# A change to a kernel

A Trainium2 kernel in Tile for eight cores. Each change is traced through the code before it is run; then its result is given, and at the end why.

## The inputs

From the reference program:

~~~python
D_MODEL = 2048
BATCH = 1
SEQ = 512
DEPTH = 1
HEAD_DIM = 128
ROPE_THETA = 10000.0
BLOCK = 128
A_PATTERNS = ((128, 1), (512, 4), (2048, 16))
A_HEADS_PER_GROUP = 4
A_GROUPS = len(A_PATTERNS)
A_HEADS = A_HEADS_PER_GROUP * A_GROUPS
A_QKV = A_HEADS * HEAD_DIM
A_OUT = A_HEADS_PER_GROUP * HEAD_DIM
B_Q_HEADS = 8
B_KV_HEADS = 2
B_GROUP = B_Q_HEADS // B_KV_HEADS
B_WINDOW = 128
B_Q = B_Q_HEADS * HEAD_DIM
B_KV = B_KV_HEADS * HEAD_DIM
IN_COLS = 3 * A_QKV + B_Q + 2 * B_KV + 2 * D_MODEL
PEER_HEADS = 8
PEER_QDIM = 256
PEER_HALF = PEER_QDIM // 2
N_KEYS = 128
N_EXPERTS = N_KEYS * N_KEYS
PEER_TOPK = 16
PEER_CHUNK = 128
PLE_DIM = 256
LN_EPS = 1e-5
DN_ALPHA = (2 * DEPTH) ** 0.25
DN_BETA = (8 * DEPTH) ** -0.25
kernel_name = "hybrid_dilated_swa_peer_deepnorm"
_drawn_inputs = setup_float32
def setup_float32(seed: int = 0) -> dict:
    key = jax.random.key(0)
    ks = jax.random.split(key, 18)
    f = jnp.float32
    def nrm(k, shape, scale):
        return jax.random.normal(k, shape, f) * scale
    return {
        "x": nrm(ks[0], (BATCH, SEQ, D_MODEL), 1.0),
        "p": nrm(ks[1], (DEPTH, BATCH, SEQ, PLE_DIM), 1.0),
        "w_in": nrm(ks[2], (DEPTH, D_MODEL, IN_COLS), D_MODEL ** -0.5),
        "sinks": nrm(ks[3], (DEPTH, B_Q_HEADS), 0.5),
        "w_branch_a": nrm(ks[4], (DEPTH, A_OUT, D_MODEL), A_OUT ** -0.5),
        "w_branch_b": nrm(ks[5], (DEPTH, B_Q, D_MODEL), B_Q ** -0.5),
        "w_out": nrm(ks[6], (DEPTH, D_MODEL, D_MODEL), DN_BETA * D_MODEL ** -0.5),
        "ln1_g": 1.0 + nrm(ks[7], (DEPTH, D_MODEL), 0.02),
        "ln1_b": nrm(ks[8], (DEPTH, D_MODEL), 0.02),
        "peer_wq": nrm(ks[9], (DEPTH, D_MODEL, PEER_HEADS * PEER_QDIM), D_MODEL ** -0.5),
        "peer_subkeys": nrm(ks[10], (DEPTH, PEER_HEADS, 2, N_KEYS, PEER_HALF), PEER_HALF ** -0.5),
        "peer_u": nrm(ks[11], (DEPTH, N_EXPERTS, D_MODEL), D_MODEL ** -0.5),
        "peer_v": nrm(ks[12], (DEPTH, N_EXPERTS, D_MODEL), DN_BETA * PEER_HEADS ** -0.5),
        "ple_gate": nrm(ks[13], (DEPTH, D_MODEL, D_MODEL), D_MODEL ** -0.5),
        "ple_proj": nrm(ks[14], (DEPTH, PLE_DIM, D_MODEL), DN_BETA * PLE_DIM ** -0.5),
        "ln2_g": 1.0 + nrm(ks[15], (DEPTH, D_MODEL), 0.02),
        "ln2_b": nrm(ks[16], (DEPTH, D_MODEL), 0.02),
    }
def setup_float32(seed=0):
    import zlib
    import numpy as np
    out = dict(_drawn_inputs(seed))
    spreads = {}
    factors = {'sinks': 8.0, 'ln2_g': 2.748, 'ln2_b': 2.901}
    for name, (base, spread) in spreads.items():
        noise = np.random.default_rng([zlib.crc32(name.encode()), seed]).standard_normal(out[name].shape)
        drawn = base * np.exp(spread * noise) if base else spread * noise
        out[name] = __import__('jax').numpy.asarray(drawn.astype(out[name].dtype))
    for name, factor in factors.items():
        out[name] = (out[name] * factor).astype(out[name].dtype)
    return out
def setup_inputs():
    return {k: jnp.asarray(v).astype(jnp.bfloat16) for k, v in setup_float32(0).items()}
~~~

## The kernel

This version passes the check below. Parts that the changes do not touch are left out, as marked.

~~~python
import numpy as np
import concourse.bass as bass
import concourse.tile as tile
from concourse import mybir
from concourse.kernels.custom_comms import mesh
BF = mybir.dt.bfloat16
F32 = mybir.dt.float32
U32 = mybir.dt.uint32
ALU = mybir.AluOpType
ACTF = mybir.ActivationFunctionType
AX = mybir.AxisListType
RG = [list(range(8))]
ALPHA = float(2.0 ** 0.25)
SCALE = float(128.0 ** -0.5)
NEG = -1e30
ALL = ("core_a", "core_b", "hbm")
def input_shard_spec():
    return {
        "sinks": (None, ALL),
        "w_branch_a": (None, None, ALL),
        "w_branch_b": (None, None, ALL),
        "w_out": (None, ALL, None),
# ... lines 23 to 29 left out
def _tables():
# ... lines 31 to 41 left out
        def g0(rel):
            d = (2 * i + p)[:, None] - (128 * rel + 2 * (blk % 64) + np.where(blk < 64, p, 1 - p))[None, :]
            return (d >= 0) & (d <= 128)
# ... lines 45 to 54 left out
    iota = np.tile(np.arange(128, dtype=np.float32)[None, :], (128, 1))
# ... lines 56 to 59 left out
def kernel(tc, ins, outs):
# ... lines 61 to 73 left out
    slot = pid // 2
# ... lines 75 to 77 left out
    with ExitStack() as es:
        cst = es.enter_context(tc.tile_pool(name="cst", bufs=1))
        blk = es.enter_context(tc.tile_pool(name="blk", bufs=22))
        b8 = es.enter_context(tc.tile_pool(name="b8", bufs=6))
        wk = es.enter_context(tc.tile_pool(name="wk", bufs=2))
        dr = es.enter_context(tc.tile_pool(name="dr", bufs=1, space=bass.MemoryType.DRAM))
        ps = es.enter_context(tc.tile_pool(name="ps", bufs=2, space=bass.MemoryType.PSUM))
        flip = [0]
        def evac(out, in_, scale=None, act=False):
            flip[0] += 1
            if act or flip[0] % 2:
                if scale is None:
                    nc.scalar.copy(out, in_)
                else:
                    nc.scalar.mul(out, in_, scale)
            else:
                if scale is None:
                    nc.vector.tensor_copy(out, in_)
                else:
                    nc.vector.tensor_scalar(out, in_, scale, None, ALU.mult)
        def mm():
            return ps.tile([128, 512], F32, name="mm", tag="mm", bufs=4)
        def aux():
            return ps.tile([128, 512], F32, name="aux", tag="aux", bufs=2)
        def auxt():
            return ps.tile([128, 8, 128], BF, name="auxt", tag="aux", bufs=2)
        def utr():
            return ps.tile([128, 8, 128], BF, name="utr", tag="utr", bufs=2)
        def b4(shape, dt, name):
            return blk.tile(shape, dt, name=name, tag="blk")
        def t8(shape, dt, name):
            return b8.tile(shape, dt, name=name, tag="b8")
        def sm2(shape, dt, name):
            return wk.tile(shape, dt, name=name, tag="t2", bufs=6)
        turn = [0]
        def stream():
            turn[0] += 1
            return f"s{turn[0] % 4}"
        def a2a(out, in_, pattern=None):
            mesh.tile_mesh_alltoall_device(tc, out, in_, pattern, replica_groups=RG, stream=stream())
        def ag(out, in_):
            mesh.tile_mesh_allgather_device(tc, out, in_, "R p f -> S p R f", replica_groups=RG, stream=stream())
        with tc.manual_schedule(engines={mybir.EngineType.PE}):
            clock = [0.0]
            later = []
            def after(delay, cost, fn):
                later.append((clock[0] + delay, len(later), cost, fn))
            def due(limit):
                while True:
                    ready = [e for e in later if e is not None and e[0] <= limit]
                    if not ready:
                        return
                    e = min(ready, key=lambda z: (z[0], z[1]))
                    later[e[1]] = None
                    clock[0] = max(clock[0], e[0]) + e[2]
                    e[3]()
            def pe(cost, fn, arrive=0.0):
                due(max(clock[0], arrive))
                clock[0] = max(clock[0], arrive)
                fn()
                clock[0] += cost
            fillers = []
            def hold(dst, src):
                nc.vector.tensor_copy(dst, src)
            def fill():
                while any(e is not None for e in later):
                    nxt = min(e[0] for e in later if e is not None)
                    if nxt <= clock[0] or not fillers:
                        due(max(nxt, clock[0]))
                    else:
                        cost, fn = fillers.pop(0)
                        fn()
                        clock[0] += cost
            def pairs(ap):
                return ap.bitcast(F32)
            cc = cst.tile([128, 512], BF, name="cc")
# ... lines 154 to 157 left out
            def load_quad(h):
                t = b4([128, 4, 512], BF, "wqd")
                nc.sync.dma_start(out=t[:], in_=v[:, h * 4:(h + 1) * 4, :])
                wqd.append(t)
            for tb in range(4):
                t = b4([128, 2048], BF, "xr")
                nc.sync.dma_start(out=t[:], in_=x_d[tb * 128:(tb + 1) * 128, :])
                xr.append(t)
# ... lines 166 to 169 left out
            def load_mat(col):
                t = b4([128, 16, 128], BF, "wm")
                nc.sync.dma_start(out=t[:], in_=w_d[:, bass.ds(col, 128)].rearrange("(k p) c -> p k c", p=128))
                return t
            def load_rows(dram, src=None):
                res = []
                v = dram.rearrange("(a c i s) n -> a i c s n", a=4, c=8, s=2)
                for h in range(2):
                    t = b4([128, 8, 256], BF, "wrows")
                    if src is not None:
                        hold(t[0:1, 0, 0:1], src)
                    for a in range(4):
                        nc.sync.dma_start(out=t[a * 32:(a + 1) * 32].rearrange("p (c s) n -> p c s n", s=2), in_=v[a][:, h * 4:(h + 1) * 4])
                    res.append(t)
                return lambda k, c: res[k // 8][:, k % 8, c * 128:(c + 1) * 128]
            def load_pair(dram, src=None):
                res = []
                v = dram.rearrange("(k p) c -> p k c", p=128)
                for h in range(2):
                    t = b4([128, 8, 256], BF, "wpair")
                    if src is not None:
                        hold(t[0:1, 0, 0:1], src)
                    nc.sync.dma_start(out=t[:], in_=v[:, h * 8:(h + 1) * 8, :])
                    res.append(t)
                return lambda k, c: res[k // 8][:, k % 8, c * 128:(c + 1) * 128]
            w_sn = load_mat(4096 + pid * 128 + kvh * 1024)
            load_quad(3)
            rp = b4([128, 2, 1024], BF, "rp")
            nc.sync.dma_start(out=rp[:, :, 0:512], in_=rope_d[:, :, :].rearrange("a p t -> p a t"))
            nc.sync.dma_start(out=rp[:, :, 512:768], in_=rope_d[:, :, bass.ds(par * 256, 256)].rearrange("a p t -> p a t"))
            nc.sync.dma_start(out=rp[:, :, 768:1024], in_=rope_d[:, :, bass.ds(256 - par * 256, 256)].rearrange("a p t -> p a t"))
            w_qB = load_mat(4608 + pid * 128)
            mb = cst.tile([128, 256], BF, name="mb")
            nc.sync.dma_start(out=mb[:], in_=mb_d[:, :])
            snk_b = cst.tile([128, 1], BF, name="snk_b")
            nc.sync.dma_start(out=snk_b[:], in_=ins["sinks"][0:1, :].to_broadcast([128, 1]))
            ma = b4([128, 1408], BF, "ma")
            nc.sync.dma_start(out=ma[:], in_=ma_d[bass.ds(par, 1), :, :].rearrange("a p t -> p (a t)"))
            snk = cst.tile([128, 2], F32, name="snk")
            xo = b4([128, 2, 512], BF, "xo")
            xv = x_d.rearrange("(q b j e) (a f) -> q e a j b f", q=4, b=2, e=2, a=4)
            for a in range(4):
# ... lines 212 to 214 left out
            def x_block(tb):
                for h in range(2):
                    t = utr() if h else auxt()
                    for k in range(8):
                        nc.tensor.transpose(t[:, k, :], xr[tb][:, (h * 8 + k) * 128:(h * 8 + k + 1) * 128], ident)
                    ov = xT[h][:].rearrange("p k (a m) -> p k a m", a=2)[:, :, :, tb * 64:(tb + 1) * 64]
                    evac(ov, t[:].rearrange("p k (m a) -> p k a m", a=2))
            def xall(k):
                return xT[k // 8][:, k % 8, :]
            uts, urs, wqs = [], [], []
            hT = [None, None]
            def u_fetch(src=None):
                if len(urs) < 16:
                    ec = len(urs)
                    ur = b4([128, 4, 512], BF, "ur")
                    if src is not None:
                        hold(ur[0:1, 0, 0:1], src)
                    v = ins["peer_u"][0][ec * 128:(ec + 1) * 128, :].rearrange("(b j) (a f) -> a j b f", b=4, a=4)
                    for a in range(4):
                        nc.sync.dma_start(out=ur[a * 32:(a + 1) * 32], in_=v[a])
                    urs.append(ur)
            def u_load():
                ec = len(uts)
                ut = b4([128, 8, 128, 2], BF, "ut")
                uts.append(ut)
                nc.vector.transpose(pairs(ut[:].rearrange("p c e s -> p (c e s)")).rearrange("p (c b j) -> p c b j", c=8, b=4),
                                    pairs(urs[ec][:].rearrange("p b f -> p (b f)")).rearrange("p (b c i) -> p c b i", b=4, c=8))
                u_fetch()
            wo = []
            lnt = b4([128, 512], BF, "lnt")
            nc.gpsimd.memset(lnt[:], 0.0)
            for n, nm in enumerate(("ln1_g", "ln1_b")):
                for a in range(4):
                    nc.sync.dma_start(out=lnt[a * 32 + n:a * 32 + n + 1, :], in_=ins[nm][0:1, a * 512:(a + 1) * 512])
            lng = cst.tile([8, 2, 256], BF, name="lng")
            for n, nm in enumerate(("ln2_g", "ln2_b")):
                nc.sync.dma_start(out=lng[:, n, :], in_=ins[nm][0].rearrange("(d f) -> d f", d=8))
            sel = cst.tile([8, 128], BF, name="sel")
            nc.sync.dma_start(out=sel[:], in_=sel_d[:, :])
            tok = cst.tile([128, 128], F32, name="tok")
            nc.sync.dma_start(out=tok[:], in_=tok_d[:, :])
            wba = b4([128, 4, 256], BF, "wba")
            nc.sync.dma_start(out=wba[:], in_=ins["w_branch_a"][0].rearrange("(k p) c -> p k c", p=128))
            wbb = b4([128, 8, 256], BF, "wbb")
            nc.sync.dma_start(out=wbb[:], in_=ins["w_branch_b"][0].rearrange("(k p) c -> p k c", p=128))
            for k in range(2):
                t = b4([128, 2048], BF, "wo")
                nc.sync.dma_start(out=t[:], in_=ins["w_out"][0][k * 128:(k + 1) * 128, :])
                wo.append(t)
            wop = []
            def permute_wo():
                for k in range(2):
                    t = b4([128, 16, 128], BF, "wop")
                    for e in range(2):
                        nc.gpsimd.tensor_scalar(t[:].rearrange("p (c s) (a i) -> p s c a i", s=2, a=4)[:, e],
                                                wo[k][:].rearrange("p (a c i s) -> p s c a i", a=4, c=8, s=2)[:, e], 0.5, None, ALU.mult)
                    wop.append(t)
            wbr = [wba, wbb]
# ... lines 273 to 277 left out
            def quad_cols(t, tb):
                return t.rearrange("p (a b m) -> p b a m", a=2, b=4)[:, tb]
            def quad_first(tb):
                for j in range(4):
                    if tb == 0:
                        quads[j] = mm()
                    for k in range(4):
                        nc.tensor.matmul(quad_cols(quads[j][:], tb), wqd[0][:, k, j * 128:(j + 1) * 128], quad_cols(xall(k), tb), start=tb == 0 and k == 0, stop=False)
            def quad(j, part):
                q = quads[j]
                for k in range(part * 4, part * 4 + 4):
                    nc.tensor.matmul(q[:], wqd[k // 4][:, k % 4, j * 128:(j + 1) * 128], xall(k), start=False, stop=k == 15)
                if part < 3:
                    return
                nc.scalar.copy(zs[:, 2 * j, :], q[:])
                nc.vector.tensor_copy(zs[:, 2 * j + 1, 0:256], q[:, 256:512])
                nc.vector.tensor_copy(zs[:, 2 * j + 1, 256:512], q[:, 0:256])
            def single(w, dst, q):
                def part(p):
                    for k in range(p * 4, p * 4 + 4):
                        nc.tensor.matmul(q[:], w[:, k, :], xall(k), start=k == 0, stop=k == 15)
                    if p == 3:
                        nc.scalar.copy(dst, q[:])
                for p in range(4):
                    pe(1.05, lambda: part(p))
            zq = cst.tile([128, 512], BF, name="zq")
# ... lines 304 to 308 left out
            def quad_parts(part):
                for j in range(4):
                    pe(1.05, lambda: quad(j, part))
            quad_parts(1)
            quad_parts(2)
            def blocks(ap):
                return ap.rearrange("p (b a m) -> p a b m", b=4, a=2)
            def halves(ap):
                return ap.rearrange("p (a b m) -> p a b m", a=2, b=4)
            def roped(src, tab, dst, in_blocks):
                n, w = src.shape[1], src.shape[2]
                a = wk.tile([128, 2, 768], BF, name="ra", tag="ra")
                for e in range(2):
                    nc.vector.tensor_tensor(a[:, e, 0:n * w].rearrange("p (n w) -> p n w", n=n), src,
                                            tab[:, e:e + 1, :].to_broadcast([128, n, w]), ALU.mult)
                def second():
                    for c0 in range(0, n * w, 512):
                        m = min(512, n * w - c0)
                        r = aux()
                        nc.tensor.matmul(r[:, 0:m], ident, a[:, 0, c0:c0 + m], start=True, stop=False)
                        nc.tensor.matmul(r[:, 0:m], swap, a[:, 1, c0:c0 + m], start=False, stop=True)
                        if in_blocks:
                            nc.scalar.copy(blocks(dst), halves(r[:]))
                        else:
                            nc.scalar.copy(dst[:, c0:c0 + m], r[:, 0:m])
                after(1.3, n * w * 0.001, second)
            def tokens_major(src, n, o):
                t = utr()
                for b in range(n):
                    nc.tensor.transpose(t[:, b, :], src[:, b * 128:(b + 1) * 128], ident)
                nc.scalar.copy(o[:], t[:, 0:n, :])
            tab_t, tab_o, tab_ox = rp[:, :, 0:512], rp[:, :, 512:768], rp[:, :, 512:1024]
            qB = cst.tile([128, 512], BF, name="qB")
            kB = cst.tile([128, 512], BF, name="kB")
            vB = cst.tile([128, 4, 128], BF, name="vB")
            qAt = cst.tile([128, 768], BF, name="qAt")
            kA0 = cst.tile([128, 512], BF, name="kA0")
            kA12 = cst.tile([128, 512], BF, name="kA12")
            vA0 = cst.tile([128, 4, 128], BF, name="vA0")
            vA1 = cst.tile([128, 2, 128], BF, name="vA1")
            vA2 = cst.tile([128, 2, 128], BF, name="vA2")
            zf = zrn[:].rearrange("p r t -> p (r t)")
            def consume_a():
                roped(zr[:, 3:4, :], tab_ox, kA0[:], True)
                roped(zr[:, 0:3, 0:256], tab_o, qAt[:], False)
                roped(zr[:, 4:6, 0:256], tab_o, kA12[:], False)
# ... lines 355 to 358 left out
                nc.vector.tensor_copy(blocks(v_[:]), halves(zr[:, 6, :]))
                after(1.5, 0.3, lambda: tokens_major(v_[:], 4, vA0))
                after(0.5, 0.15, lambda: tokens_major(zr[:, 7, 0:256], 2, vA1))
                permute_wo()
                join("a")
            def consume_b():
                kz = sm2([128, 512], BF, "kz")
                nc.vector.tensor_copy(kz[:], zf[:, bass.ds(2048 + kvh * 512, 512)])
                roped(kz[:].unsqueeze(1), tab_t, kB[:], True)
                v_ = sm2([128, 512], BF, "v_")
                vz = sm2([128, 512], BF, "vz")
                nc.vector.tensor_copy(vz[:], zf[:, bass.ds(3072 + kvh * 512, 512)])
                nc.vector.tensor_copy(blocks(v_[:]), halves(vz[:]))
                after(2.5, 0.3, lambda: tokens_major(v_[:], 4, vB))
                v2 = sm2([128, 256], BF, "v2")
                nc.vector.tensor_copy(v2[:], zf[:, bass.ds(pid * 256, 256)])
                after(2.5, 0.15, lambda: tokens_major(v2[:], 2, vA2))
                join("b")
            def consume_q():
                roped(zq[:].unsqueeze(1), tab_t, qB[:], True)
                join("q")
            def nat(t, b):
                return t[:, b * 128:(b + 1) * 128]
            def attend(kind, pieces, mask, init, dst, done=None):
                n = len(pieces)
                w = n * 128
                sm = wk.tile([128, 896], F32, name="sm", tag="w4", bufs=3)
                mx = wk.tile([128, 5], F32, name="mx", tag="mx", bufs=6)
                for c0 in range(0, n, 4):
                    s = mm()
                    m1 = min(n, c0 + 4)
                    for m in range(c0, m1):
                        nc.tensor.matmul(s[:, (m - c0) * 128:(m - c0 + 1) * 128], pieces[m][0], pieces[m][1], start=True, stop=True)
                    last = m1 == n
                    sl = slice(c0 * 128, m1 * 128)
                    nc.vector.tensor_tensor_reduce(sm[:, sl], s[:, 0:(m1 - c0) * 128], mask[:, sl], 1.0, init if c0 == 0 else mx[:, 4:5],
                                                   ALU.add, ALU.max, mx[:, 0:1] if last else mx[:, 4:5])
                nc.vector.tensor_scalar(mx[:, 1:2], mx[:, 0:1], -SCALE, None, ALU.mult)
                pb = sm2([128, 896], BF, "pb")
                nc.scalar.activation(pb[:, 0:w], sm[:, 0:w], ACTF.Exp, bias=mx[:, 1:2], scale=SCALE, accum_out=mx[:, 2:3])
                if kind == "b":
                    nc.scalar.activation(mx[:, 3:4], snk[:, 1:2], ACTF.Exp, bias=mx[:, 1:2])
                    nc.vector.tensor_tensor(mx[:, 2:3], mx[:, 2:3], mx[:, 3:4], ALU.add)
                nc.vector.reciprocal(mx[:, 2:3], mx[:, 2:3])
                def second():
                    t = utr()
                    for m in range(n):
                        nc.tensor.transpose(t[:, m, :], pb[:, m * 128:(m + 1) * 128], ident)
                    pt = sm2([128, 7, 128], BF, "pt")
                    evac(pt[:, 0:n, :], t[:, 0:n, :])
                    def third():
                        o = aux()
                        for m in range(n):
                            nc.tensor.matmul(o[:, 0:128], pt[:, m, :], pieces[m][2], start=m == 0, stop=m == n - 1)
                        ob = wk.tile([128, 128], BF, name="ob", tag="ob", bufs=3)
                        nc.vector.tensor_scalar(ob[:], o[:, 0:128], mx[:, 2:3], None, ALU.mult)
                        def fourth():
                            t2 = auxt()
                            nc.tensor.transpose(t2[:, 0, :], ob[:], ident)
                            nc.scalar.copy(dst, t2[:, 0, :] if kind == "a" else t2[:, 0, :].rearrange("p (a m) -> p a m", a=2))
                            if done is not None:
                                done()
                        after(0.6 + n * 0.07, 0.07, fourth)
                    after(0.6 + n * 0.18, n * 0.07, third)
                after(1.2 + n * 0.35, n * 0.07, second)
            osA = cst.tile([128, 256], BF, name="osA")
            osB = cst.tile([128, 512], BF, name="osB")
            orA = b4([128, 8, 256], BF, "orA")
            orB = t8([128, 8, 512], BF, "orB")
            ob_v = osB[:].rearrange("p (a m) -> p a m", a=2)
            left = [4, 2]
            def done_b():
                left[0] -= 1
                if left[0] == 0:
                    ag(orB[:], osB[:])
            def done_a():
                left[1] -= 1
                if left[1] == 0:
                    ag(orA[:], osA[:])
                    after(3.0, 0.0, lambda: None)
            def attend_b(b):
                pcs = [(nat(qB, b), nat(kB, kb), vB[:, kb, :]) for kb in ((b - 1, b) if b else (0,))]
                attend("b", pcs, mb[:, (0 if b else 128):256], snk[:, 0:1], ob_v[:, :, b * 64:(b + 1) * 64],
                       done_b)
            def attend_a(u):
                sl = slice(u * 128, (u + 1) * 128)
                pcs = [(qAt[:, sl], nat(kA0, kb), vA0[:, kb, :]) for kb in ((1, 2, 3) if u else (0, 1))]
                for g in (1, 2):
                    for kb in range(u + 1):
                        qo, ko = g * 256, (g - 1) * 256
                        pcs.append((qAt[:, qo + u * 128:qo + (u + 1) * 128], kA12[:, ko + kb * 128:ko + (kb + 1) * 128], (vA1 if g == 1 else vA2)[:, kb, :]))
                attend("a", pcs, ma[:, 512:1408] if u else ma[:, 0:512], -3e38, osA[:, sl],
                       done_a)
            joined = []
            def join(kind):
                joined.append(kind)
                if "a" in joined and "b" in joined and len(joined) == 2 or kind != "q" and len(joined) == 3:
                    after(2.6, 0.4, lambda: attend_a(1))
                    after(3.4, 0.4, lambda: attend_a(0))
                if len(joined) == 3:
                    for b in range(4):
                        after(4.0 + 1.2 * b, 0.3, lambda b=b: attend_b(b))
            single(w_sn, zsn[:], aux())
            ag(zrn[:], zsn[:])
            after(4.6, 0.0, consume_b)
            quad_parts(3)
            a2a(zr[:], zs[:])
            after(4.4, 0.0, consume_a)
            single(w_qB, zq[:], mm())
            after(0.8, 0.0, consume_q)
            nc.vector.tensor_scalar(snk[:, 0:1], snk_b[:], 1.0 / SCALE, None, ALU.mult)
            nc.vector.tensor_copy(snk[:, 1:2], snk_b[:])
            iot = cst.tile([128, 128, 8], BF, name="iot")
            nc.vector.tensor_copy(iot[:], iota.unsqueeze(2).to_broadcast([128, 128, 8]))
            iota8 = iot[:]
            sg = b4([128, 4, 2, 256], BF, "sg")
            def gate(h, n, c):
                st = [0]
                q = []
                def part():
                    if st[0] == 0:
                        q.append(mm())
                    for k in range(st[0], st[0] + 8):
                        nc.tensor.matmul(q[0][:, 0:256], gw[n](k, c), xall(k).rearrange("p (r t) -> p r t", r=8)[:, :, h * 32:(h + 1) * 32], start=k == 0, stop=k == 15)
                    st[0] += 8
                    if st[0] == 16:
                        if h == 1 and n == 1:
                            u_load()
                        nc.scalar.activation(sg[:, n * 2 + c, h, :], q[0][:, 0:256], ACTF.Tanh, scale=0.5)
                return part
            for h in range(2):
                for n in range(2):
                    for c in range(2):
                        part = gate(h, n, c)
                        for _ in range(2):
                            if h == 0:
                                pe(1.05, part)
                            else:
                                fillers.append((1.05, part))
            sk = wk.tile([128, 2, 128], BF, name="sk", tag="m1")
            nc.sync.dma_start(out=sk[:], in_=ins["peer_subkeys"][0][0].rearrange("c n d -> n c d"))
            pr = wk.tile([128, 4, 256], BF, name="pr", tag="w4", bufs=3)
            nc.sync.dma_start(out=pr[:], in_=ins["p"][0][0].rearrange("(b t) c -> t b c", t=128))
            skT = cst.tile([128, 2, 128], BF, name="skT")
            pT = cst.tile([128, 2, 512], BF, name="pT")
            xm = cst.tile([128, 16, 64], BF, name="xm")
            lnp = cst.tile([128, 2, 16], F32, name="lnp")
            def tables():
                xf = wk.tile([128, 8, 64, 2], BF, name="xf", tag="ra")
# ... lines 508 to 510 left out
                lnf = wk.tile([128, 8, 32, 2], BF, name="lnf", tag="mg")
# ... lines 512 to 518 left out
            def p_table():
                t = utr()
                for tb in range(4):
                    for h in range(2):
                        nc.tensor.transpose(t[:, h * 4 + tb, :], pr[:, tb, h * 128:(h + 1) * 128], ident)
                for c in range(2):
                    for a in range(2):
                        nc.vector.tensor_copy(pT[:, c, :].rearrange("p (h a r t) -> p a r h t", h=2, a=2, r=4)[:, a],
                                              t[:, c * 4:(c + 1) * 4, :].rearrange("p r (h t a) -> p a r h t", h=2, a=2)[:, a])
            fillers.append((0.15, tables))
            fillers.append((0.6, p_table))
            def layer_norm(y, n, gi, dst, cont, then=None):
                cat = wk.tile([128, 16, 2, n], BF, name="cat", tag="cat", bufs=1)
                nc.vector.tensor_copy(cat[:, :, 0, :], y)
                warm = wk.tile([128, 1], F32, name="warm", tag="warm")
                nc.scalar.activation(warm[:], y[:, 0, 0:1], ACTF.Sqrt, scale=0.0)
                nc.scalar.activation(cat[:, :, 1, :], y, ACTF.Square)
                def stats():
                    st = aux()
                    for c in range(16):
                        nc.tensor.matmul(st[:, 0:2 * n], ones, cat[:, c, :, :], start=c == 0, stop=c == 15)
                    mu, e2 = st[:, 0:n], st[:, n:2 * n]
                    mv = wk.tile([128, 3, n], F32, name="mv", tag="mv")
                    nc.vector.tensor_copy(mv[:, 2, :], mu)
                    nc.vector.tensor_tensor(mv[:, 0, :], mv[:, 2, :], mv[:, 2, :], ALU.mult)
                    nc.vector.scalar_tensor_tensor(mv[:, 1, :], e2, 1e-5, mv[:, 0, :], ALU.add, ALU.subtract)
                    nc.scalar.activation(mv[:, 1, :], mv[:, 1, :], ACTF.Sqrt)
                    shp = [128, 16, n]
                    nc.vector.tensor_tensor(y, y, mv[:, 2:3, :].to_broadcast(shp), ALU.subtract)
                    nc.vector.tensor_tensor(y, y, lnp[:, gi, :].unsqueeze(2).to_broadcast(shp), ALU.mult)
                    nc.vector.reciprocal(mv[:, 1, :], mv[:, 1, :])
                    nc.vector.tensor_tensor(y, y, mv[:, 1:2, :].to_broadcast(shp), ALU.mult)
                    nc.vector.tensor_tensor(dst, y, lnp[:, gi + 1, :].unsqueeze(2).to_broadcast(shp), ALU.add)
                    after(1.5 + 0.08 * n, 0.0, cont)
                    if then is not None:
                        after(0.2, 0.3, then)
                after(0.5 + 0.04 * n, 0.55, stats)
            h1f = cst.tile([128, 16, 64], F32, name="h1f")
            oA = orA[:].rearrange("p (j a) (r t) -> p j (a r) t", j=4, r=4)
            def branch(h, c, mg):
                hs = slice(h * 32, (h + 1) * 32)
                y = mm()
                for i in range(8):
                    nc.tensor.matmul(y[:, 256:512], wbr[1][:, i, c * 128:(c + 1) * 128],
                                     orB[:, i, :].rearrange("p (r t) -> p r t", r=8)[:, :, hs], start=i == 0, stop=i == 7)
                for j in range(4):
                    nc.tensor.matmul(y[:, 0:256], wbr[0][:, j, c * 128:(c + 1) * 128], oA[:, j, :, hs], start=j == 0, stop=j == 3)
                m1 = wk.tile([128, 2, 256], BF, name="m1", tag="m1")
                for a in range(2):
                    nc.vector.scalar_tensor_tensor(m1[:, a, :], sg[:, a * 2 + c, h, :], 1.0, y[:, a * 256:(a + 1) * 256], ALU.add, ALU.mult)
                nc.vector.tensor_tensor(mg[:, c, :], m1[:, 0, :], m1[:, 1, :], ALU.add)
            def w_out_part(c2, mg, ms):
                q = mm()
                for ci in range(2):
                    c = c2 * 2 + ci
                    for k in range(2):
                        nc.tensor.matmul(q[:, ci * 256:(ci + 1) * 256], wop[k][:, c, :], mg[:, k, :], start=k == 0, stop=k == 1)
                evac(ms[:, :, c2 * 2:c2 * 2 + 2, :], q[:].rearrange("p (c s t) -> p s c t", c=2, s=8), act=True)
            def mixed(h, mr):
                hs = slice(h * 32, (h + 1) * 32)
# ... lines 579 to 581 left out
                y = h1f[:, :, hs]
                nc.vector.scalar_tensor_tensor(y, xm[:, :, hs], ALPHA, q[:].rearrange("p (c t) -> p c t", c=16), ALU.mult, ALU.add)
                h1s = wk.tile([128, 16, 32], BF, name="h1s", tag="h1s", bufs=1)
                def cont():
                    hT[h] = t8([128, 8, 512], BF, "hT")
                    ag(hT[h][:], h1s[:].rearrange("p c t -> p (c t)"))
                    nc.gpsimd.tensor_tensor(y, y, lnp[:, 1, :].unsqueeze(2).to_broadcast([128, 16, 32]), ALU.add)
                    after(5.2, 4.2, lambda: queries(h))
                layer_norm(y, 32, 0, h1s[:], cont, waiting[0] if h == 1 else None)
            def hk(h, k):
                return hT[h][:, :, k * 32:(k + 1) * 32]
            tv = cst.tile([128, 4, 2, 16], F32, name="tv")
            ti = cst.tile([128, 4, 2, 16], U32, name="ti")
            bv = cst.tile([128, 4, 16], F32, name="bv")
            bi = cst.tile([128, 4, 16], U32, name="bi")
            gs = cst.tile([128, 4, 2], F32, name="gs")
            pk = cst.tile([128, 4, 3, 16], BF, name="pk")
            ksend = cst.tile([16, 3, 512], BF, name="ksend")
            iota16 = iota8[:, 0:16, 0]
            gr = [None, None]
            def top16(vals, idx, src, scratch):
                nc.vector.max(vals[:, 0:8], src)
                nc.vector.max_index(idx[:, 0:8], vals[:, 0:8], src)
                nc.vector.match_replace(scratch, vals[:, 0:8], src, -3e38)
                nc.vector.max(vals[:, 8:16], scratch)
                nc.vector.max_index(idx[:, 8:16], vals[:, 8:16], scratch)
            seen = [False, False]
            waiting = []
            def queries(h):
                seen[h] = True
                qT = sm2([128, 2, 256], BF, "qT")
                q = mm()
                for c in range(2):
                    for k in range(16):
                        nc.tensor.matmul(q[:, c * 256:(c + 1) * 256], wqs[0](k, c), hk(h, k), start=k == 0, stop=k == 15)
                nc.scalar.copy(qT[:], q[:].rearrange("p (c t) -> p c t", c=2))
                if h == 0:
                    waiting.append(lambda: scores(h, qT))
                else:
                    after(4.2 + 1.0, 0.3, lambda: scores(h, qT))
            def scores(h, qT):
                for tl in range(2):
                    tb = h * 2 + tl
                    q = aux()
                    for c in range(2):
                        nc.tensor.matmul(q[:, c * 128:(c + 1) * 128], qT[:, c, tl * 128:(tl + 1) * 128], skT[:, c, :], start=True, stop=True)
                    ss = sm2([128, 2, 128], F32, "ss")
                    nc.scalar.copy(ss[:], q[:, 0:256].rearrange("p (c n) -> p c n", c=2))
# ... lines 630 to 640 left out
                ge = wk.tile([128, 2, 16], F32, name="ge", tag="ge")
                nc.vector.tensor_tensor(ge[:], bv[:, hb, :], bv[:, hb, 0:1].to_broadcast([128, 2, 16]), ALU.subtract)
                nc.scalar.activation(ge[:], ge[:], ACTF.Exp)
                nc.vector.tensor_reduce(gs[:, hb, 0], ge[:], AX.X, ALU.add)
                nc.vector.reciprocal(gs[:, hb, 1], gs[:, hb, 0])
                nc.vector.tensor_tensor(pk[:, hb, 2, :], ge[:], gs[:, hb, 1:2].to_broadcast([128, 2, 16]), ALU.mult)
                tif = wk.tile([128, 2, 2, 16], F32, name="tif", tag="tif")
                nc.vector.tensor_copy(tif[:], ti[:, hb])
                ab = wk.tile([128, 2, 32], U32, name="ab", tag="ab")
                abf = wk.tile([128, 2, 32], F32, name="abf", tag="abf")
# ... lines 651 to 654 left out
                eq = wk.tile([128, 2, 32, 16], F32, name="eq", tag="w4", bufs=3)
                for c in range(2):
                    nc.vector.tensor_tensor(eq[:, c], abf[:, c, :].unsqueeze(2).to_broadcast([128, 32, 16]),
                                            iota16.unsqueeze(1).to_broadcast([128, 32, 16]), ALU.is_equal)
                    eqv = eq[:, c].rearrange("p (b k) a -> p b k a", b=2)
                    nc.vector.tensor_tensor(eqv, eqv, tif[:, :, c, :].unsqueeze(2).to_broadcast([128, 2, 16, 16]), ALU.mult)
                    idf = wk.tile([128, 32], F32, name="idf", tag="idf")
                    nc.vector.tensor_reduce(idf[:], eq[:, c], AX.X, ALU.add)
                    nc.vector.tensor_copy(pk[:, hb, c, :], idf[:].rearrange("p (b k) -> p b k", b=2))
                after(16.0 if h == 0 else 20.0, 0.4, lambda: pack(h))
            def pack(h):
                t = auxt()
                for tl in range(2):
                    for c in range(3):
                        nc.tensor.transpose(t[0:16, c * 2 + tl, :], pk[:, h * 2 + tl, c, :], ident)
                nc.vector.tensor_copy(ksend[:, :, h * 256:(h + 1) * 256], t[0:16, 0:6, :].rearrange("p (c b) t -> p c (b t)", c=3))
                kr = wk.tile([128, 3, 32], BF, name="kr", tag="kr")
                a2a(kr[:], ksend[:, :, h * 256:(h + 1) * 256], "R k c (S t) -> S (R k) c t")
                gsd = t8([128, 8, 16, 32], BF, "gsd")
                for t0 in range(0, 32, 8):
                    after((16.0 if h == 0 else 13.0) + t0 * 0.375, 0.0, lambda t0=t0: one_hot(h, t0, kr, gsd))
            def one_hot(h, t0, kr, gsd):
                oh = wk.tile([128, 2, 128, 8], BF, name="oh", tag="w4", bufs=3)
                for c in range(2):
                    nc.vector.tensor_tensor(oh[:, c], kr[:, c:c + 1, t0:t0 + 8].to_broadcast([128, 128, 8]), iota8, ALU.is_equal)
                nc.vector.tensor_tensor(oh[:, 0], oh[:, 0], kr[:, 2:3, t0:t0 + 8].to_broadcast([128, 128, 8]), ALU.mult)
                for e in range(2):
                    after(2.2 + 1.3 * e, 0.27, lambda e=e: products(h, t0, e, oh, gsd))
            def products(h, t0, e, oh, gsd):
                q = aux() if e else ps.tile([128, 512], F32, name="utq", tag="utr", bufs=2)
                for i in range(4):
                    nc.tensor.matmul(q[:, i * 128:(i + 1) * 128], oh[:, 1, :, e * 4 + i], oh[:, 0, :, e * 4 + i], start=True, stop=True)
                a = t0 + e * 4
                evac(act=True, out=gsd[:].rearrange("p s l t -> p (s l) t")[:, :, a:a + 4], in_=q[:].rearrange("p (t i) -> p i t", t=4))
                if a == 28:
                    g = t8([128, 8, 16, 32], BF, "gr")
                    a2a(g[:].rearrange("p s l t -> p s (l t)"), gsd[:].rearrange("p s l t -> p s (l t)"))
                    gr[h] = g
                    for fn in on_gate[h]:
                        fn()
            def embed(c, pls):
# ... lines 696 to 701 left out
                th = sm2([128, 512], BF, "th")
                nc.scalar.activation(th[:], q[:], ACTF.Tanh, scale=0.5)
                r = aux()
                for k in range(2):
                    nc.tensor.matmul(r[:], pj[:, k, c * 128:(c + 1) * 128], pT[:, k, :], start=k == 0, stop=k == 1)
                for h in range(2):
                    hc = slice(h * 256, (h + 1) * 256)
                    nc.vector.scalar_tensor_tensor(pls[h][:, :, c, :], th[:, hc].rearrange("p (s t) -> p s t", s=8), 1.0,
                                                   r[:, hc].rearrange("p (s t) -> p s t", s=8), ALU.add, ALU.mult)
            def embed_add(h, pls):
                plr = sm2([128, 8, 64], BF, "plr")
                a2a(plr[:], pls[h][:].rearrange("p s c t -> p s (c t)"))
                nc.gpsimd.tensor_scalar(hbp[:, :, h * 32:(h + 1) * 32], plr[:].rearrange("p s (c t) -> p (s c) t", c=2), 0.5, None, ALU.mult)
            on_gate = [[], []]
            gls = []
            def weigh(h, ec, gl):
                gv = gl[:, h * 256:(h + 1) * 256].rearrange("p (b r t) -> p b r t", b=2, r=8)
                nc.vector.tensor_tensor(gv, gv, gr[h][:, :, ec, :].rearrange("p r (b t) -> p b r t", b=2), ALU.mult)
            def expert(ec, h):
                q = mm()
                for k in range(16):
                    nc.tensor.matmul(q[:, 0:256], uts[ec][:, k // 2, :, k % 2], hk(h, k).rearrange("p r (b t) -> p b r t", b=2), start=k == 0, stop=k == 15)
                if ec // 4 == len(gls):
                    gls.append(b4([128, 4, 512], BF, "gl"))
                gl = gls[ec // 4][:, ec % 4, :]
                nc.scalar.activation(gl[:, h * 256:(h + 1) * 256], q[:, 0:256], ACTF.Gelu)
                if gr[h] is None:
                    on_gate[h].append(lambda: weigh(h, ec, gl))
                else:
                    weigh(h, ec, gl)
            fill()
            for h in range(2):
                mg = wk.tile([128, 2, 256], BF, name="mg", tag="mg")
                ms = t8([128, 8, 16, 32], BF, "ms")
                mr = t8([128, 8, 512], BF, "mr")
                while fillers and h == 1:
                    cost, fn = fillers.pop(0)
                    pe(cost, fn)
                for c in range(2):
                    pe(1.6, lambda c=c: branch(h, c, mg))
                if h == 0 and fillers:
                    cost, fn = fillers.pop(0)
                    pe(cost, fn)
# ... lines 745 to 747 left out
                for _ in range(2):
                    u_load()
                after(5.2 if h == 0 else 8.0, 2.1, lambda h=h, mr=mr: mixed(h, mr))
            pj = cst.tile([128, 2, 256], BF, name="pj")
            nc.sync.dma_start(out=pj[:], in_=ins["ple_proj"][0].rearrange("(k p) c -> p k c", p=128))
            hbp = wk.tile([128, 16, 64], BF, name="hbp", tag="ra")
            pls = [wk.tile([128, 8, 2, 32], BF, name="pls", tag="m1") for _ in range(2)]
            vt = []
            def v_fetch():
                ec = len(vt)
                if ec < 16:
                    t = b4([128, 2048], BF, "vt")
                    nc.sync.dma_start(out=t[:], in_=ins["peer_v"][0][ec * 128:(ec + 1) * 128, :])
                    vt.append(t)
            def row_tables():
                q = aux()
                nc.tensor.matmul(q[:], sel[:], lng[:].rearrange("d n f -> d (n f)"), start=True, stop=True)
                nc.vector.tensor_copy(gb, q[:])
                hb = wk.tile([128, 16, 64], BF, name="hb", tag="ra")
                nc.gpsimd.tensor_scalar(hb[:], h1f[:], ALPHA, None, ALU.mult)
                hrow = b8.tile([64, 2048], BF, name="hrow", tag="b8")
                def second():
                    for h in range(2):
                        t = utr()
                        for c in range(8):
                            nc.tensor.transpose(t[0:64, c, :], hbp[:, h * 8 + c, :], ident)
                        evac(act=True, out=hrow[:, h * 1024:(h + 1) * 1024], in_=t[0:64, :, :].rearrange("p c d -> p (c d)"))
                    hv = hrow[:].rearrange("t (a c i s) -> t s c a i", a=4, c=8, s=2)
                    for h in range(2):
# ... lines 777 to 782 left out
                    bounce = dr.tile([64, 2048], BF, name="bounce")
                    nc.sync.dma_start(out=bounce[:, :], in_=hrow[:])
                    for d in range(8):
                        nc.sync.dma_start(out=base[d * 16:(d + 1) * 16, :, :],
                                          in_=bounce[:, d * 256:(d + 1) * 256].rearrange("(b t) f -> t b f", t=16))
                after(2.0, 2.2, second)
            late = t8([128, 6, 256], BF, "late")
            base, gb = late[:, 0:4, :], late[:, 4:6, :].rearrange("p n f -> p (n f)")
            def next_due():
                ts = [e[0] for e in later if e is not None]
                return min(ts) if ts else None
            n = [0, 0]
            asked = [False, False]
            pg = None
            while n[1] < 16:
                while len(uts) < min(16, n[0] + 4):
                    u_load()
                if len(uts) == 16:
                    room = 22 - (16 - n[1]) - 4 - (2 if pg is not None and n[1] < 12 else 0)
                    while len(vt) < min(room, 16):
                        v_fetch()
                if n[1] == 4 and pg is None:
                    pg = load_rows(ins["ple_gate"][0])
                if seen[0] and n[0] < 16 and (n[0] <= n[1] or (not seen[1] and n[0] < 8)):
                    pe(2.1, lambda: expert(n[0], 0))
                    n[0] += 1
                elif seen[1]:
                    pe(2.1, lambda: expert(n[1], 1))
                    n[1] += 1
                    if n[1] in (10, 11):
                        pe(4.8, lambda c=n[1] - 10: embed(c, pls))
                        if n[1] == 11:
                            for h in range(2):
                                embed_add(h, pls)
                    if n[1] == 14:
                        pe(0.3, row_tables)
                else:
                    due(max(next_due(), clock[0]))
            while len(vt) < 16:
                v_fetch()
            def rows(b, a):
                return outs[0][0].rearrange("(r4 t a) d -> a r4 t d", r4=4, t=64, a=2)[a][:, b * 16:(b + 1) * 16, :]
            def v_part(b, c4, snd):
                q = mm()
                for ec in range(16):
                    nc.tensor.matmul(q[:], gls[ec // 4][:, ec % 4, b * 128:(b + 1) * 128], vt[ec][:, c4 * 512:(c4 + 1) * 512], start=ec == 0, stop=ec == 15)
                if b == 3:
                    for e in range(2):
                        evac(snd[:, c4 * 512 + e * 256:c4 * 512 + (e + 1) * 256], q[:, e * 256:(e + 1) * 256])
                else:
                    evac(snd[:, c4 * 512:(c4 + 1) * 512], q[:])
            def finish_block(b, rcv):
                if b == 3:
                    q = aux()
                    y = q[:, 0:256]
                    nc.tensor.matmul(y, ident, base[:, b, :], start=True, stop=False)
                    for r in range(8):
                        nc.tensor.matmul(y, ident, rcv[:, r, :], start=False, stop=r == 7)
                else:
                    s4 = wk.tile([128, 4, 256], F32, name="s4", tag="w4", bufs=3)
                    nc.vector.tensor_tensor(s4[:], rcv[:, 0:4, :], rcv[:, 4:8, :], ALU.add)
                    nc.vector.tensor_tensor(s4[:, 0:2, :], s4[:, 0:2, :], s4[:, 2:4, :], ALU.add)
                    nc.vector.tensor_tensor(s4[:, 0, :], s4[:, 0, :], s4[:, 1, :], ALU.add)
                    nc.vector.tensor_tensor(s4[:, 0, :], s4[:, 0, :], base[:, b, :], ALU.add)
                    y = s4[:, 0, :]
                st2 = wk.tile([128, 2], F32, name="st2", tag="st2")
                yq = wk.tile([128, 2, 256], F32, name="yq", tag="ra")
                ys, sq = yq[:, 0, :], yq[:, 1, :]
                nc.scalar.activation(sq, y, ACTF.Square, accum_out=st2[:, 1:2])
                nc.vector.tensor_scalar(ys, y, 1.0, 0.0, ALU.mult, ALU.add, accum_out=st2[:, 0:1])
                def stats():
                    m = aux()
                    nc.tensor.matmul(m[:, 0:2], tok[:], st2[:], start=True, stop=True)
                    mv = wk.tile([128, 4], F32, name="mv2", tag="mv2")
                    nc.vector.tensor_copy(mv[:, 0:2], m[:, 0:2])
                    nc.vector.tensor_tensor(mv[:, 2:3], mv[:, 0:1], mv[:, 0:1], ALU.mult)
                    nc.vector.scalar_tensor_tensor(mv[:, 3:4], mv[:, 1:2], 1e-5, mv[:, 2:3], ALU.add, ALU.subtract)
                    nc.scalar.activation(mv[:, 3:4], mv[:, 3:4], ACTF.Sqrt)
                    nc.vector.scalar_tensor_tensor(ys, ys, mv[:, 0:1], gb[:, 0:256], ALU.subtract, ALU.mult)
                    nc.vector.reciprocal(mv[:, 3:4], mv[:, 3:4])
                    h2 = wk.tile([128, 256], BF, name="h2", tag="mg")
                    nc.vector.scalar_tensor_tensor(h2[:], ys, mv[:, 3:4], gb[:, 256:512], ALU.mult, ALU.add)
                    fr = wk.tile([128, 2048], BF, name="fr", tag="w4", bufs=3)
                    mesh.tile_mesh_allgather_device(tc, fr[:].rearrange("p (d f) -> p d f", d=8), h2[:], "R (d t) f -> S (R t) d f", sizes={"t": 16},
                                                    replica_groups=RG, stream=stream())
                    for a in range(2):
                        (nc.sync if a == 0 else nc.scalar).dma_start(out=rows(b, a), in_=fr[a * 64:(a + 1) * 64, :])
                after(1.0 if b == 3 else 5.5, 0.1, stats)
            for b in range(4):
                snd = wk.tile([128, 2048], BF, name="snd", tag="w4", bufs=3)
                rcv = wk.tile([128, 8, 256], BF, name="rcv", tag="w4", bufs=3)
                cuts = [0, 4] if b < 3 else [0, 3, 4]
                for lo, hi in zip(cuts[:-1], cuts[1:]):
                    for c4 in range(lo, hi):
                        pe(4.2, lambda c4=c4: v_part(b, c4, snd))
                    mesh.tile_mesh_alltoall_device(tc, rcv[lo * 32:hi * 32], snd[:, lo * 512:hi * 512].rearrange("p (d f) -> p d f", f=256),
                                                   "R (S t) d f -> S (d t) R f", sizes={"t": 16}, replica_groups=RG, stream=stream())
                after(3.9, 1.2, lambda b=b, rcv=rcv: finish_block(b, rcv))
            fill()
~~~

## The check

Each version is built for the chip and then run in the instruction-level simulator with its race detector on. The run must end, and the outputs must be finite and agree with the reference within bounds. A version can fail by a data race, a semaphore race, a deadlock, NaN or inf, wrong values, a read of memory that it has not written, or a refusal by the build. The simulator fills memory that was never written with NaN and refuses most reads of bytes that still belong to an earlier tile. Tile gives a tile its slot at its first write; tiles of one tag take their slots in the order in which the code first writes them, while other ready work may be reordered; a deadlock over slots is found when the kernel is built.

## Change 1, to the kernel above

~~~diff
--- before.py
+++ after.py
@@ -418,9 +418,9 @@
                             nc.scalar.copy(dst, t2[:, 0, :] if kind == "a" else t2[:, 0, :].rearrange("p (a m) -> p a m", a=2))
                             if done is not None:
                                 done()
-                        after(0.6 + n * 0.07, 0.07, fourth)
-                    after(0.6 + n * 0.18, n * 0.07, third)
-                after(1.2 + n * 0.35, n * 0.07, second)
+                        after(1.0 + n * 0.07, 0.07, fourth)
+                    after(1.0 + n * 0.18, n * 0.07, third)
+                after(1.8 + n * 0.4, n * 0.07, second)
             osA = cst.tile([128, 256], BF, name="osA")
             osB = cst.tile([128, 512], BF, name="osB")
             orA = b4([128, 8, 256], BF, "orA")
~~~

### Trace

1. The diff has one hunk inside `attend`: the delays given to `after` for `fourth` (0.6 becomes 1.0), `third` (0.6 becomes 1.0) and `second` (1.2 + 0.35n becomes 1.8 + 0.4n). Operands, shapes and indices are unchanged. What moves is the PE emission order, and with it first-write order in tags `t2`, `aux` (2 slots, shared by `aux()` and `auxt()`) and `ob` (3).

2. Is emission order binding? `tc.manual_schedule(engines={mybir.EngineType.PE})` fixes PE to code order, and `due` runs entries sorted by time, adding each cost to `clock`. The delays are therefore program order, not hints. Data dependencies still follow the tiles, so the question is about slots.

3. Tag `t2`: `pb` lives until the transposes of `second`, `pt` until the matmuls of `third`. Six attends exist, each holding one such tile apart from the handover in `second`, where `pb` frees before `pt` is needed. At most five others plus the new one fit six slots. Tag `mx` has 6 for 6, and `sm` is freed by ACT without a later PE step. Both close.

4. Clock by hand, t=0 at `ag(zrn[:], zsn[:])`. `consume_b` fires at 5.25, `consume_a` at 9.36, and `consume_q` at 10.41 during the h=0 gate parts. Lines inside `consume_a` are left out; the visible entries are used. The attends are then emitted, with clock after cost: a1 15.66, a0 16.06, b0 16.36, b1 17.71, b2 18.01, b3 19.36. Piece counts are a1 n=7, a0 n=4, b0 n=1, the others n=2.

5. New `second` times: b0 18.56, a0 19.46, a1 20.26, b1 20.31, b2 20.61, b3 21.96. Gate part 6 (limit 19.06) emits second b0, whose third is due 20.61. Part 7 (limit 20.48) emits seconds a0, a1, b1, with thirds at 22.48, 23.51, 22.75. Part 8 (limit 22.44) emits second b2, third b0 and second b3; fourth b0 is due 23.72, and thirds b2, b3 are due 23.94, 24.15. The part ends at 23.84.

6. `fill` then calls `due(23.84)`: thirds a0, b1, a1, then fourth b0. The clock is 24.82 and fourth a0 and b1 are both due 25.40. `due(24.82)` next emits third b2 and third b3, reaching 25.10. One gate filler using `mm` follows, then fourth a0. PE order is thus: third b0, a0, b1, a1; fourth b0; third b2, b3; fourth a0.

7. Does three-deep `ob` stand this? Tiles `ob` of b0, a0, b1 fill the three slots. The `ob` of a1 waits for the transpose of fourth b0. That transpose writes `t2 = auxt()`; of the two `aux` slots one holds a1's `o`, and the other frees when b1's `ob` is written. Fourth b0 proceeds, so this first pinch resolves and a1 takes b0's `ob` slot.

8. Now third b2 and third b3. `ob` is held by a0, b1, a1, none of whose `fourth` has been emitted. Each third takes `o = aux()`, and `nc.vector.tensor_scalar(ob[:], o[:, 0:128], ...)`, which frees `o`, has no `ob` slot to write. Both `aux` slots are occupied by the `o` of b2 and b3. Next comes `nc.tensor.transpose(t2[:, 0, :], ob[:], ident)` of fourth a0, whose `t2` needs an `aux` slot. That slot frees only after an `ob` slot does, and an `ob` slot frees only after this transpose. The circle is complete: aux waits on ob, ob on the transpose, the transpose on aux.

9. Could other work break it? DVE or ACT reordering cannot, since the missing release is a PE instruction and PE order is fixed. The filler gate uses `mm` and releases neither tag. With the old delays, fourth a0 and b1 precede any state with two stalled thirds: only a1's third comes late, leaving one `aux` slot to the fourths. That agrees with the passing version.

10. Timing margins: the left-out part of `consume_a` could shift the clock, but fourth a0 trails third b3 by 1.25, so a small shift leaves the order. The `u_load` calls in fillers touch `blk` only and come later than this point matters. No race arises, since Tile's dependencies still cover each tile.

11. The sole fault is the slot cycle between `aux` and `ob`, fixed by PE order and independent of run timing. It is expected to surface when the kernel is built.

Verdict before the run: it deadlocks (chance of passing: 6 in 100).

### Result

The version deadlocked.

~~~text
concourse.bass_interp.DeadlockException: Deadlock detected!
Tile ob_805 (needed by I-806, InstTensorScalarPtr from kernel.py::414) is waiting for a slot of tag 'ob' (without tag= or offset=, a tile's tag is its name) of pool 'wk' (bufs=3); all of that tag's slots are held by ob_782, ob_787, ob_797.
Tile auxt_821 (needed by I-822, InstMatmult from kernel.py::417) is waiting for a slot of tag 'aux' of pool 'ps' (bufs=2); all of that tag's slots are held by aux_802, aux_807.
If the tiles on a line above must be live at the same time, raise bufs= for their tag or give some of them another tag.
Core 0, ins I-811, InstTensorScalarPtr from kernel.py::414 deadlocked waiting for instruction I-806, InstTensorScalarPtr from kernel.py::414 to start in instruction I-811
Core 0, ins I-823, InstTensorCopy from kernel.py::418 deadlocked waiting for instruction I-822, InstMatmult from kernel.py::417 to complete in instruction I-823
Core 0, ins I-825, InstMatmult from kernel.py::417 deadlocked waiting for instruction I-822, InstMatmult from kernel.py::417 to start in instruction I-825
Core 0, ins I-826, InstTensorCopy from kernel.py::418 deadlocked waiting for instruction I-825, InstMatmult from kernel.py::417 to complete in instruction I-826
Core 0, ins I-828, InstMatmult from kernel.py::417 deadlocked waiting for instruction I-806, InstTensorScalarPtr from kernel.py::414 to complete in instruction I-828
Core 0, ins I-828, InstMatmult from kernel.py::417 deadlocked waiting for instruction I-825, InstMatmult from kernel.py::417 to start in instruction I-828
Core 0, ins I-831, InstMatmult from kernel.py::417 deadlocked waiting for instruction I-828, InstMatmult
~~~

## Trying a fix

Step 8 found this cycle: `ob_805` waits while `ob_782`, `ob_787`, `ob_797` hold the three slots, `aux_802` and `aux_807` hold both `aux` slots, and `auxt_821` lacks one. Six `ob` slots supply one per attend; single-buffering `tif`, `ab` and `abf` pays their 768 bytes.

~~~diff
--- before.py
+++ after.py
@@ -411,5 +411,5 @@
                         for m in range(n):
                             nc.tensor.matmul(o[:, 0:128], pt[:, m, :], pieces[m][2], start=m == 0, stop=m == n - 1)
-                        ob = wk.tile([128, 128], BF, name="ob", tag="ob", bufs=3)
+                        ob = wk.tile([128, 128], BF, name="ob", tag="ob", bufs=6)
                         nc.vector.tensor_scalar(ob[:], o[:, 0:128], mx[:, 2:3], None, ALU.mult)
                         def fourth():
@@ -645,8 +645,8 @@
                 nc.vector.reciprocal(gs[:, hb, 1], gs[:, hb, 0])
                 nc.vector.tensor_tensor(pk[:, hb, 2, :], ge[:], gs[:, hb, 1:2].to_broadcast([128, 2, 16]), ALU.mult)
-                tif = wk.tile([128, 2, 2, 16], F32, name="tif", tag="tif")
+                tif = wk.tile([128, 2, 2, 16], F32, name="tif", tag="tif", bufs=1)
                 nc.vector.tensor_copy(tif[:], ti[:, hb])
-                ab = wk.tile([128, 2, 32], U32, name="ab", tag="ab")
-                abf = wk.tile([128, 2, 32], F32, name="abf", tag="abf")
+                ab = wk.tile([128, 2, 32], U32, name="ab", tag="ab", bufs=1)
+                abf = wk.tile([128, 2, 32], F32, name="abf", tag="abf", bufs=1)
                 biv = bi[:, hb, :].rearrange("p a b -> p (a b)")
                 nc.vector.tensor_scalar(ab[:, 0, :], biv, 4, None, ALU.logical_shift_right)
~~~

With six `ob` slots for six attends, every `o` is drained without a later `fourth`, so `aux` keeps moving. Space is neutral: three slots of 256 bytes are added and three removed. The tiles `tif`, `ab` and `abf` are made once per half, and their printed uses need no later PE step. A remaining risk is a second slot cycle from the longer delays, or a use of those tags in lines left out. Chance of passing: 88 in 100.

The patched version passed the check.

The run confirms that the patched version builds and passes with the longer delays kept; it was not run on a chip. The patch cures the fault for the check. It gives up double buffering of `tif`, `ab` and `abf`, so the second half's first writes to them wait for the first half's last uses. No run tested whether that saving of 768 bytes was needed, or the `ob` hunk alone.

## Why change 1 failed

`tc.manual_schedule(engines={mybir.EngineType.PE})` fixes PE to emission order, so a slot that is released only through a later PE instruction cannot be freed early. Before the change the shorter delays left only a1's third stalled on `ob` when the fourth of a0 came, and that transpose took the other `aux` slot. Order, not slot count, protected these lines.

On a chip. The build stops while the instructions are being ordered, so no program exists and nothing reaches a chip.

The trace in hindsight. The verdict before the run, a deadlock, was right. Step 8 decided it, resting on the order found in steps 5 and 6. Recounted from the printed costs, those times hold: fourth b0 due 23.72, thirds b2 and b3 due 23.94 and 24.15, fourths a0 and b1 due 25.40. Step 9's account of the old delays also recounts correctly: fourth a0 is due near 23.82. Steps 4 and 10 rested on the left-out lines of `consume_a`; the message bears out the predicted order. The patched version keeps the new delays and passes with six `ob` slots, so the longer delays alone do not make the deadlock; four or five slots were not tried.

To carry over. When a change alters the delays that set a fixed PE order, replay the emission order and check, for tags held across stages such as `aux` and `ob`, that a PE instruction which releases one tag and needs a slot of the other is not placed behind producers that fill every slot of that other tag and can drain only after it has run.
